# A change to a kernel

A Trainium2 kernel in Tile for eight cores. Each change is traced through the code before it is run; then its result is given, and at the end why.

## The inputs

From the reference program:

~~~python
D_MODEL = 1024
BATCH = 1
SEQ = 256
DEPTH = 1
N_HEADS = 16
HEAD_DIM = 64
ATTN_W = N_HEADS * HEAD_DIM
Q_BLOCK = 128
LRU_W = D_MODEL
N_LRU_BLOCKS = 16
LRU_BLOCK = LRU_W // N_LRU_BLOCKS
CONV_W = 4
LRU_C = 8.0
N_BRANCHES = 2
IN_COLS = 3 * ATTN_W + N_HEADS + 2 * LRU_W + N_BRANCHES * D_MODEL
SPLITS = (ATTN_W, 2 * ATTN_W, 3 * ATTN_W, 3 * ATTN_W + N_HEADS,
          3 * ATTN_W + N_HEADS + LRU_W, 3 * ATTN_W + N_HEADS + 2 * LRU_W)
N_EXPERTS = 32
TOP_K = 4
D_EXPERT = D_MODEL
SWIGLU_ALPHA = 1.702
SWIGLU_LIMIT = 7.0
EXPERT_BLOCK = 256
RMS_EPS = 1e-6
kernel_name = "hybrid_fox_rglru_moe_block"
_drawn_inputs = setup_float32
def setup_float32(seed: int = 0) -> dict:
    key = jax.random.key(0)
    ks = jax.random.split(key, 24)
    L, D, E, I = DEPTH, D_MODEL, N_EXPERTS, D_EXPERT
    nrm = lambda k, shape, s: jax.random.normal(k, shape, jnp.float32) * s
    u = jax.random.uniform(ks[9], (L, LRU_W), jnp.float32, 0.9, 0.999)
    p = u ** (1.0 / LRU_C)
    return {
        "x": nrm(ks[0], (BATCH, SEQ, D), 1.0),
        "norm1_scale": 1.0 + nrm(ks[1], (L, D), 0.02),
        "w_in": nrm(ks[2], (L, D, IN_COLS), D ** -0.5),
        "f_bias": 2.0 + nrm(ks[3], (L, N_HEADS), 0.5),
        "gate_bias": nrm(ks[4], (L, N_BRANCHES * D), 0.02),
        "conv_w": nrm(ks[5], (L, CONV_W, LRU_W), CONV_W ** -0.5),
        "conv_b": nrm(ks[6], (L, LRU_W), 0.02),
        "rg_wa": nrm(ks[7], (L, N_LRU_BLOCKS, LRU_BLOCK, LRU_BLOCK), LRU_BLOCK ** -0.5),
        "rg_ba": nrm(ks[8], (L, N_LRU_BLOCKS, LRU_BLOCK), 0.02),
        "rg_wx": nrm(ks[10], (L, N_LRU_BLOCKS, LRU_BLOCK, LRU_BLOCK), LRU_BLOCK ** -0.5),
        "rg_bx": nrm(ks[11], (L, N_LRU_BLOCKS, LRU_BLOCK), 0.02),
        "rg_lambda": jnp.log(p / (1.0 - p)),
        "w_attn_proj": nrm(ks[12], (L, ATTN_W, D), ATTN_W ** -0.5),
        "w_rec_proj": nrm(ks[13], (L, LRU_W, D), LRU_W ** -0.5),
        "w_out": nrm(ks[14], (L, D, D), D ** -0.5),
        "norm2_scale": 1.0 + nrm(ks[15], (L, D), 0.02),
        "router_w": nrm(ks[16], (L, D, E), D ** -0.5),
        "router_b": nrm(ks[17], (L, E), 0.01),
        "moe_w1": nrm(ks[18], (L, E, D, 2 * I), D ** -0.5),
        "moe_b1": nrm(ks[19], (L, E, 2 * I), 0.02),
        "moe_w2": nrm(ks[20], (L, E, I, D), I ** -0.5),
        "moe_b2": nrm(ks[21], (L, E, D), 0.02),
        "final_norm_scale": 1.0 + nrm(ks[22], (D,), 0.02),
    }
def setup_float32(seed=0):
    import zlib
    import numpy as np
    out = dict(_drawn_inputs(seed))
    spreads = {}
    factors = {'gate_bias': 10.237,
     'rg_ba': 15.421,
     'rg_bx': 10.443,
     'moe_b1': 5.281,
     'moe_b2': 6.088,
     'final_norm_scale': 22.706}
    for name, (base, spread) in spreads.items():
        noise = np.random.default_rng([zlib.crc32(name.encode()), seed]).standard_normal(out[name].shape)
        drawn = base * np.exp(spread * noise) if base else spread * noise
        out[name] = __import__('jax').numpy.asarray(drawn.astype(out[name].dtype))
    for name, factor in factors.items():
        out[name] = (out[name] * factor).astype(out[name].dtype)
    return out
def setup_inputs():
    return {k: jnp.asarray(v).astype(jnp.bfloat16) for k, v in setup_float32(0).items()}
~~~

## The kernel

This version passes the check below.

~~~python
import numpy as np
import concourse.bass as bass
import concourse.tile as tile
from concourse import mybir
from concourse.kernels.custom_comms.mesh import (
    tile_mesh_allgather_device,
    tile_mesh_alltoall_device,
)
ACT = mybir.ActivationFunctionType
ALU = mybir.AluOpType
AX = mybir.AxisListType
BF = mybir.dt.bfloat16
F32 = mybir.dt.float32
CORES = ("core_a", "core_b", "hbm")
G8 = [list(range(8))]
CAP = 64
LO = 64
REST = 256 - LO
HR = REST // 2
NW = 25
AHEAD = 1.5
SMALL = 20
EPS = 1e-6
def input_shard_spec():
    return {
        "f_bias": (None, CORES),
        "conv_w": (None, None, CORES),
        "conv_b": (None, CORES),
        "rg_wa": (None, CORES, None, None),
        "rg_ba": (None, CORES, None),
        "rg_wx": (None, CORES, None, None),
        "rg_bx": (None, CORES, None),
        "rg_lambda": (None, CORES),
        "w_attn_proj": (None, None, CORES),
        "w_rec_proj": (None, None, CORES),
        "w_out": (None, None, CORES),
        "router_w": (None, CORES, None),
        "moe_w1": (None, CORES, None, None),
        "moe_b1": (None, CORES, None),
        "moe_w2": (None, CORES, None, None),
        "moe_b2": (None, CORES, None),
    }
def _after(tc, ins, earlier):
    tc.add_manual_dep(ins.ins, earlier.ins.name,
                      mybir.DependencyInfo(mybir.DependencyClass.Sync, mybir.DependencyReason.DATA))
def kernel(tc, ins, outs):
    nc = tc.nc
    mm = nc.tensor.matmul
    act = nc.scalar.activation
    V = nc.vector
    G = nc.gpsimd
    ET = mybir.EngineType
    pid_v = nc.vector.partition_id()
    LNEXP = "natural_log_exp_and_others"
    with (
        tc.sbuf_pool(name="wpool", bufs=NW) as wpool,
        tc.sbuf_pool(name="cpool", bufs=1) as cp,
        tc.sbuf_pool(name="bpool", bufs=1) as bp,
    ):
        mixer = tc.sbuf_pool(name="mixer", bufs=1)
        sp = mixer.__enter__()
        ms = tc.manual_schedule(engines={ET.PE, ET.Activation, ET.DVE, ET.SP})
        ms.__enter__()
        x_ap = ins["x"][0]
        xt = sp.tile([128, 2, 1024], BF, name="xt", tag="t4a")
        for m in range(2):
            (nc.sync if m == 0 else nc.scalar).dma_start(out=xt[:, m, :], in_=x_ap[m * 128:m * 128 + 128, :])
        pid = nc.sync.partition_id()
        wproj = {}
        def load_proj(nm):
            t = bp.tile([128, 8, 128], BF, name=nm)
            nc.sync.dma_start(out=t[:], in_=ins[nm][0].rearrange("(p c) n -> p c n", c=8))
            wproj[nm] = t
        win_ap = ins["w_in"][0].rearrange("(c p) n -> p c n", p=128)
        win = {}
        def load_win(nm, off):
            t = sp.tile([128, 8, 128], BF, name=f"win_{nm}")
            nc.sync.dma_start(out=t[:], in_=win_ap[:, :, bass.ds(pid * 128 + off, 128)])
            win[nm] = t
        load_win("xr", 3088)
        pr0 = cp.tile([32, 128], BF, name="pr0")
        pr1 = cp.tile([32, 128], BF, name="pr1")
        pr2 = cp.tile([32, 128], BF, name="pr2")
        V.memset(pr0[:], 0.0)
        V.memset(pr1[:], 0.0)
        V.memset(pr2[:], 0.0)
        gb_ap = ins["gate_bias"][0].rearrange("(g c) -> g c", g=2)
        wf = sp.tile([128, 8, 2], BF, name="wf")
        nc.sync.dma_start(out=wf[:], in_=win_ap[:, :, bass.ds(pid * 2 + 3072, 2)])
        load_win("q", 0)
        load_win("k", 1024)
        load_win("v", 2048)
        load_win("yr", 4112)
        load_win("ga", 5136)
        load_win("gr", 6160)
        nc.sync.dma_start(out=pr2[8:10, :], in_=gb_ap[:, bass.ds(pid * 128, 128)])
        nc.sync.dma_start(out=pr2[10:11, :], in_=ins["norm2_scale"][:, bass.ds(pid * 128, 128)])
        for nm in ("w_attn_proj", "w_rec_proj", "w_out"):
            load_proj(nm)
        sm = nc.scalar.dma_start
        row = lambda ap: ap.rearrange("(o p) -> o p", o=1)
        sm(out=pr0[0:8, :], in_=ins["norm1_scale"][0].rearrange("(c p) -> c p", p=128))
        sm(out=pr0[15:16, :], in_=ins["rg_lambda"][:])
        sm(out=pr0[16:17, 0:2], in_=ins["f_bias"][:])
        nc.scalar.preload_act_table_set(LNEXP)
        wab = cp.tile([128, 2, 64], BF, name="wab")
        rw = cp.tile([128, 32], BF, name="rw")
        rb = cp.tile([1, 32], BF, name="rb")
        fs4 = cp.tile([4, 256], BF, name="fs4")
        b12 = cp.tile([128, 3072], BF, name="b12")
        ones_t = cp.tile([128, 128], BF, name="ones_t")
        ones = ones_t[:]
        V.memset(ones, 1.0)
        wz = cp.tile([128, 256], BF, name="wz")
        V.memset(wz[:], 0.0)
        onesf = sp.tile([2, 256], F32, name="onesf")
        V.memset(onesf[:], 1.0)
        nch = sp.tile([128, 256], BF, name="nch")
        V.memset(nch[:], 0.0)
        eps = cp.tile([128, 2], F32, name="eps")
        V.memset(eps[:, 0:1], EPS)
        V.memset(eps[:, 1:2], 1.0 + 1.2e-7)
        def ctile(nm, shape, dt=BF, fill=0.0):
            t = cp.tile(shape, dt, name=nm)
            G.memset(t[:], fill)
            return t
        def pick(ap, op, fill, base, pattern, cm):
            G.affine_select(out=ap, in_=ap, compare_op=op, fill=fill, base=base,
                            pattern=pattern, channel_multiplier=cm)
        ident = ctile("ident", [128, 128])[:]
        pick(ident, ALU.not_equal, 1.0, 0, [[-1, 128]], 1)
        cmask = ctile("cmask", [128, 128])[:]
        pick(cmask, ALU.is_ge, -1e30, 0, [[-1, 128]], 1)
        sel = ctile("sel", [128, 2, 128])
        lg_ = G.dma_start
        lg_(out=pr1[8:12, :], in_=ins["conv_w"][0])
        lg_(out=pr1[12:13, :], in_=ins["conv_b"][:])
        lg_(out=pr1[13:14, :], in_=row(ins["rg_ba"][0].rearrange("b j -> (b j)")))
        lg_(out=pr1[14:15, :], in_=row(ins["rg_bx"][0].rearrange("b j -> (b j)")))
        lg_(out=wab[:, 0, :], in_=ins["rg_wa"][0].rearrange("b i j -> (b i) j"))
        lg_(out=wab[:, 1, :], in_=ins["rg_wx"][0].rearrange("b i j -> (b i) j"))
        lg_(out=pr2[0:8, :], in_=ins["norm2_scale"][0].rearrange("(c p) -> c p", p=128))
        for h in range(2):
            for q in range(2):
                pick(sel[:, h, :], ALU.not_equal, 1.0, -(h + 32 * q), [[0, 128]], 1)
        identf = ctile("identf", [128, 128], F32)
        pick(identf[:], ALU.not_equal, 1.0, 0, [[-1, 128]], 1)
        utri = ctile("utri", [128, 128], BF, 1.0)[:]
        pick(utri, ALU.is_gt, 0.0, 0, [[1, 128]], -1)
        iot_t = cp.tile([128, CAP], BF, name="iot")
        G.iota(iot_t[:], pattern=[[1, CAP]], base=-256, channel_multiplier=0,
               allow_small_or_imprecise_dtypes=True)
        iot = iot_t[:]
        iot2 = cp.tile([128, REST], BF, name="iot2")
        G.iota(iot2[:], pattern=[[1, REST]], base=LO - 256, channel_multiplier=0,
               allow_small_or_imprecise_dtypes=True)
        ident8 = ctile("ident8", [128, 128])[:]
        pick(ident8, ALU.not_equal, 0.125, 0, [[-1, 128]], 1)
        b4f = ctile("b4f", [128, 32, 4], F32, 1.0)
        pick(b4f[:], ALU.is_ge, 0.0, 0, [[-4, 32], [0, 4]], 1)
        pick(b4f[:], ALU.is_ge, 0.0, 3, [[4, 32], [0, 4]], -1)
        b4f = b4f[:].rearrange("p a b -> p (a b)")
        hot4 = ctile("hot4", [4, 32, 4])
        pick(hot4[:], ALU.not_equal, 1.0, 0, [[0, 32], [1, 4]], -1)
        hot4 = hot4[:].rearrange("p a b -> p (a b)")
        s16 = ctile("s16", [128, 16])
        for r in range(8):
            pick(s16[:], ALU.not_equal, 1.0, -16 * r, [[-1, 16]], 1)
        wide = ctile("wide", [128, 576 + 516])
        for m in range(2):
            G.tensor_copy(wide[:, m * 576:m * 576 + 516].rearrange("p (q x) -> p q x", x=129)[:, :, 0:64:4],
                          s16[:].unsqueeze(1).to_broadcast([128, 4, 16]))
        lg_(out=rw[:], in_=ins["router_w"][0])
        lg_(out=rb[:], in_=ins["router_b"][:])
        lg_(out=fs4[:], in_=ins["final_norm_scale"][:].rearrange("(q c) -> q c", q=4))
        lg_(out=b12[0:128:32, 0:2048], in_=ins["moe_b1"][0])
        lg_(out=b12[0:128:32, 2048:3072], in_=ins["moe_b2"][0])
        w1t, w2t = {}, {}
        wq = []
        def wload(out, in_, size, gate=True):
            d = nc.sync.dma_start(out=out, in_=in_)
            if gate:
                queued = 0
                for earlier, n in reversed(wq):
                    if queued >= AHEAD:
                        _after(tc, d, earlier)
                        break
                    queued += n
            wq.append((d, size))
        def load_expert_tile(i):
            e, c = divmod(i, 12)
            small = i in seq[:SMALL]
            if c < 8:
                t = wpool.tile([128, 2048], BF, name=f"w1_{e}_{c}", tag="w")
                n = 2 if small else 1
                for h in range(n):
                    cols = slice(h * 2048 // n, (h + 1) * 2048 // n)
                    wload(t[:, cols], ins["moe_w1"][0, e, c * 128:c * 128 + 128, cols], 1 / n)
                w1t[e, c] = t
            else:
                cb = c - 8
                t = wpool.tile([128, 8, 256], BF, name=f"w2_{e}_{cb}", tag="w")
                w2_ap = ins["moe_w2"][0, e].rearrange("(k p) n -> p k n", p=128)
                cuts = [0, 4, 6, 8] if i == seq[-1] else [0, 4, 8] if small else [0, 8]
                for a, b in zip(cuts, cuts[1:]):
                    wload(t[:, a:b], w2_ap[:, a:b, cb * 256:cb * 256 + 256], (b - a) / 8,
                          gate=a == 0 or small)
                w2t[e, cb] = t
        seq = []
        for st, e in ((1, 0), (1, 1), (2, 0), (1, 2), (2, 1), (1, 3), (2, 2), (2, 3)):
            seq += [12 * e + c for c in (range(8) if st == 1 else range(8, 12))]
        for i in seq[:NW]:
            load_expert_tile(i)
        with tc.psum_pool(name="ps1", bufs=8) as ps:
            bank = lambda nm, shape, dt=F32: ps.tile(shape, dt, name=nm, tag="b")
            def warm(n):
                w = bank("warm", [128, 256])
                for _ in range(n):
                    mm(w[:], ones, wz[:], start=True, stop=True)
            warm(22)
            xo = bp.tile([128, 2, 128], BF, name="xo")
            st = sp.tile([128, 4], F32, name="st")
            sq = sp.tile([128, 1024], BF, name="sq", tag="s2a")
            act(sq[:], xt[:, 0, :], ACT.Square, accum_out=st[:, 0:1])
            sq2 = sp.tile([128, 1024], BF, name="sq2", tag="s2b")
            V.scalar_tensor_tensor(sq2[:], xt[:, 1, :], 1.0, xt[:, 1, :], ALU.mult, ALU.mult,
                                   accum_out=st[:, 1:2])
            V.tensor_copy(xo[:], xt[:, :, bass.ds(pid_v * 128, 128)])
            act(st[:, 2:4], st[:, 0:2], ACT.Ln, scale=1.0 / 1024, bias=eps[:, 0:1])
            act(st[:, 2:4], st[:, 2:4], ACT.Exp, scale=-0.5)
            xs = sp.tile([128, 2, 1024], BF, name="xs")
            for m in range(2):
                V.tensor_scalar(xs[:, m, :], xt[:, m, :], st[:, 2 + m:3 + m], None, ALU.mult)
            xnT = sp.tile([128, 8, 256], BF, name="xnT")
            tps = [bank(f"tp{cg}", [128, 4, 256], BF) for cg in range(2)]
            for c in range(8):
                for m in range(2):
                    nc.tensor.transpose(tps[c // 4][:, c % 4, m * 128:m * 128 + 128],
                                        xs[:, m, c * 128:c * 128 + 128], ident)
            pt0 = bank("pt0", [128, 32], BF)
            nc.tensor.transpose(pt0[:], pr0[:], ident[0:32, 0:32])
            pf = cp.tile([128, 32], F32, name="pf")
            V.tensor_copy(pf[:], pt0[:])
            V.tensor_tensor(xnT[:, 0:4, :], tps[0][:],
                            pf[:, 0:4].unsqueeze(2).to_broadcast([128, 4, 256]), ALU.mult)
            for c in range(4, 8):
                act(xnT[:, c, :], tps[1][:, c - 4, :], ACT.Copy, scale=pf[:, c:c + 1])
            nfb = cp.tile([2, 1], F32, name="nfb")
            V.tensor_scalar(nfb[:], pf[0:2, 16:17], -1.0, None, ALU.mult)
            lt = cp.tile([128, 4], F32, name="lt")
            lam = pf[:, 15:16]
            act(lt[:, 0:1], lam, ACT.Abs)
            act(lt[:, 1:2], lt[:, 0:1], ACT.Exp, scale=-1.0)
            act(lt[:, 1:2], lt[:, 1:2], ACT.Ln, bias=1.0)
            V.tensor_scalar(lt[:, 2:3], lam, -1.0, 0.0, ALU.mult, ALU.max)
            V.tensor_tensor(lt[:, 1:2], lt[:, 1:2], lt[:, 2:3], ALU.add)
            sp8 = cp.tile([128, 2], F32, name="sp8")
            V.tensor_scalar(sp8[:, 0:1], lt[:, 1:2], -8.0, None, ALU.mult)
            V.tensor_scalar(sp8[:, 1:2], lt[:, 1:2], -16.0, None, ALU.mult)
            def projT(nm, w, n):
                p = bank(f"p_{nm}", [n, 256])
                for c in range(8):
                    mm(p[:], w[:, c, :], xnT[:, c, :], start=c == 0, stop=c == 7)
                return p
            fl = lambda nm, shape=(128, 256): sp.tile(list(shape), F32, name=nm)
            pxr = projT("xr", win["xr"], 128)
            xp = sp.tile([128, 259], BF, name="xp")
            V.memset(xp[:, 0:3], 0.0)
            V.tensor_copy(xp[:, 3:259], pxr[:])
            pfg = projT("f", wf, 2)
            pt1 = bank("pt1", [128, 32], BF)
            nc.tensor.transpose(pt1[:], pr1[:], ident[0:32, 0:32])
            pc = cp.tile([128, 32], F32, name="pc")
            V.tensor_copy(pc[:], pt1[:])
            dw = cp.tile([128, 4, 128], BF, name="dw")
            for j in range(4):
                V.tensor_scalar(dw[:, j, :], ident, pc[:, 8 + j:9 + j], None, ALU.mult)
            pu = bank("pu", [128, 256])
            for j in range(4):
                mm(pu[:], dw[:, j, :], xp[:, j:j + 256], start=j == 0, stop=j == 3)
            z = sp.tile([2, 4, 256], F32, name="z", tag="t4a")
            act(z[:, 1, :], pfg[:], ACT.Abs, bias=pf[0:2, 16:17])
            act(z[:, 1, :], z[:, 1, :], ACT.Exp, scale=-1.0)
            act(z[:, 1, :], z[:, 1, :], ACT.Ln, bias=1.0)
            V.tensor_scalar(z[:, 2, :], pfg[:], -1.0, nfb[:], ALU.mult, ALU.add)
            u = sp.tile([128, 256], BF, name="u")
            V.tensor_scalar(u[:], pu[:], pc[:, 12:13], None, ALU.add)
            qT = sp.tile([128, 256], BF, name="qT")
            kT = sp.tile([128, 256], BF, name="kT")
            pq = projT("q", win["q"], 128)
            pri = bank("pri", [128, 2, 256])
            for g2 in range(2):
                for b in range(2):
                    bs = slice(b * 64, b * 64 + 64)
                    mm(pri[bs, g2, :], wab[bs, g2, :], u[bs, :], start=g2 == 0, stop=g2 == 1)
            act(qT[:], pq[:], ACT.Copy, scale=0.125)
            pk = projT("k", win["k"], 128)
            V.scalar_tensor_tensor(z[:, 1, :], z[:, 2, :], 0.0, z[:, 1, :], ALU.max, ALU.add)
            V.tensor_tensor_scan(z[:, 3, :], onesf[:], z[:, 1, :], 0.0, ALU.mult, ALU.add)
            V.tensor_copy(nch[0:2, :], z[:, 3, :])
            V.tensor_tensor(nch[32:34, :], z[:, 3, :], nch[0:2, :], ALU.subtract)
            zri = fl("zri", (128, 2, 256))
            for g2 in range(2):
                V.tensor_scalar(zri[:, g2, :], pri[:, g2, :], pc[:, 13 + g2:14 + g2], -80.0,
                                ALU.add, ALU.max)
            V.tensor_copy(kT[:], pk[:])
            act(zri[:], zri[:], ACT.Exp, scale=-1.0)
            act(zri[:], zri[:], ACT.Ln, bias=1.0)
            act(zri[:], zri[:], ACT.Exp, scale=-1.0)
            pay1 = bp.tile([128, 2, 256], BF, name="pay1")
            nmx = sp.tile([128, 4], F32, name="nmx")
            rsum = sp.tile([128, 8], F32, name="rsum")
            P = sp.tile([128, 2, 384], BF, name="P", tag="s2a")
            Pn = sp.tile([128, 2, 384], BF, name="Pn", tag="s2b")
            PT = sp.tile([128, 2, 384], BF, name="PT")
            s = [bank(f"s{h}", [128, 384]) for h in range(2)]
            def score(h, m):
                hs = slice(h * 64, h * 64 + 64)
                n = 128 * (m + 1)
                o = s[h][:, m * 128:m * 128 + n]
                mm(o, qT[hs, m * 128:m * 128 + 128], kT[hs, 0:n], start=True, stop=False)
                mm(o, sel[:, h, :], nch[:, 0:n], start=False, stop=False)
                mm(s[h][:, m * 256:m * 256 + 128], ident, cmask, start=False, stop=True)
                return o
            vt = sp.tile([128, 2, 128], BF, name="vt")
            pv = bank("pv", [128, 2, 128])
            av = bank("av", [128, 256])
            for h in range(2):
                for m in range(2):
                    score(h, m)
            for m in range(2):
                for c in range(8):
                    mm(pv[:, m, :], xnT[:, c, m * 128:m * 128 + 128], win["v"][:, c, :],
                       start=c == 0, stop=c == 7)
            a = fl("a")
            a2 = fl("a2")
            act(a2[:], zri[:, 0, :], ACT.Exp, scale=sp8[:, 1:2])
            act(a2[:], a2[:], ACT.Ln, scale=-1.0, bias=eps[:, 1:2])
            act(a2[:], a2[:], ACT.Exp, scale=0.5)
            act(a[:], zri[:, 0, :], ACT.Exp, scale=sp8[:, 0:1])
            bb = fl("bb")
            for i in range(4):
                h, m = divmod(i, 2)
                n = 128 * (m + 1)
                o = s[h][:, m * 128:m * 128 + n]
                V.tensor_reduce(nmx[:, i:i + 1], o, AX.X, ALU.max, negate=True)
            for i in range(4):
                h, m = divmod(i, 2)
                n = 128 * (m + 1)
                o = s[h][:, m * 128:m * 128 + n]
                act(P[:, h, m * 128:m * 128 + n], o, ACT.Exp, bias=nmx[:, i:i + 1],
                    accum_out=rsum[:, i:i + 1])
            V.tensor_tensor(bb[:], zri[:, 1, :], u[:], ALU.mult)
            V.tensor_copy(vt[:], pv[:])
            pyr = projT("yr", win["yr"], 128)
            y2 = fl("y2")
            act(y2[:], pyr[:], ACT.Square)
            for h in range(2):
                for m in range(2):
                    i = h * 2 + m
                    n = 128 * (m + 1)
                    V.reciprocal(rsum[:, 4 + i:5 + i], rsum[:, i:i + 1])
                    V.tensor_scalar(Pn[:, h, m * 128:m * 128 + n], P[:, h, m * 128:m * 128 + n],
                                    rsum[:, 4 + i:5 + i], None, ALU.mult)
            pts = []
            for h in range(2):
                pt = bank(f"pt{h}", [128, 384], BF)
                for j in range(3):
                    nc.tensor.transpose(pt[:, j * 128:j * 128 + 128], Pn[:, h, j * 128:j * 128 + 128], ident)
                pts.append(pt)
            V.memset(a2[:, 0:1], 1.0)
            V.tensor_tensor(bb[:], bb[:], a2[:], ALU.mult)
            for h in range(2):
                V.tensor_copy(PT[:, h, :], pts[h][:])
            for h in range(2):
                hs = slice(h * 64, h * 64 + 64)
                mm(av[hs, :], vt[:, 0, hs], PT[:, h, 0:256], start=True, stop=False)
                mm(av[hs, 128:256], vt[:, 1, hs], PT[:, h, 256:384], start=False, stop=True)
            V.tensor_scalar(y2[:], y2[:], 0.044715, 1.0, ALU.mult, ALU.add)
            V.tensor_tensor(y2[:], y2[:], pyr[:], ALU.mult)
            V.tensor_scalar(y2[:], y2[:], -50.0, None, ALU.max)
            act(y2[:], y2[:], ACT.Exp, scale=-2 * 0.7978845608028654)
            act(y2[:], y2[:], ACT.Ln, bias=1.0)
            act(y2[:], y2[:], ACT.Exp, scale=-1.0)
            h_ = fl("h_")
            V.tensor_tensor_scan(h_[:], a[:], bb[:], 0.0, ALU.mult, ALU.add)
            V.tensor_copy(pay1[:, 0, :], av[:])
            ag1 = [bp.tile([128, 8, 256], BF, name=f"ag1{i}", tag=("x0", "x3")[i]) for i in range(2)]
            tile_mesh_allgather_device(tc, ag1[0][:], pay1[:, 0, :], "R (a b) f -> S (R a) b f",
                                       {"b": 8}, replica_groups=G8, stream="ag10")
            V.tensor_tensor(y2[:], y2[:], pyr[:], ALU.mult)
            V.tensor_tensor(pay1[:, 1, :], h_[:], y2[:], ALU.mult)
            tile_mesh_allgather_device(tc, ag1[1][:], pay1[:, 1, :], "R (a b) f -> S (R a) b f",
                                       {"b": 8}, replica_groups=G8, stream="ag11")
            pt2 = bank("pt2", [128, 32], BF)
            nc.tensor.transpose(pt2[:], pr2[:], ident[0:32, 0:32])
            pg = cp.tile([128, 32], F32, name="pg")
            V.tensor_copy(pg[:], pt2[:])
            gt2 = bp.tile([128, 2, 256], F32, name="gt2")
            for i, nm in enumerate(("ga", "gr")):
                pgg = projT(nm, win[nm], 128)
                V.tensor_scalar(gt2[:, i, :], pgg[:], pg[:, 8 + i:9 + i], -80.0, ALU.add, ALU.max)
            act(gt2[:], gt2[:], ACT.Exp, scale=-1.0)
            act(gt2[:], gt2[:], ACT.Ln, bias=1.0)
            act(gt2[:], gt2[:], ACT.Exp, scale=-1.0)
            fsp = bank("fsp", [128, 256])
            mm(fsp[:], hot4, fs4[:], start=True, stop=True)
            fsc = cp.tile([128, 256], F32, name="fsc")
            V.tensor_copy(fsc[:], fsp[:])
            rbp = bank("rbp", [128, 32])
            mm(rbp[:], ones[0:1, :], rb[:], start=True, stop=True)
            rbb = cp.tile([128, 32], F32, name="rbb")
            V.tensor_copy(rbb[:], rbp[:])
            twos = cp.tile([128, 64], BF, name="twos")
            V.memset(twos[:], 2.0)
            warm(18)
            pa = bank("pa", [128, 256])
            prr = bank("prr", [128, 256])
            for r in range(8):
                mm(pa[:], wproj["w_attn_proj"][:, r, :], ag1[0][:, r, :], start=r == 0, stop=r == 7)
            for r in range(8):
                mm(prr[:], wproj["w_rec_proj"][:, r, :], ag1[1][:, r, :], start=r == 0, stop=r == 7)
            mg = bp.tile([128, 256], BF, name="mg")
            V.tensor_tensor(gt2[:, 0, :], gt2[:, 0, :], pa[:], ALU.mult)
            V.tensor_tensor(gt2[:, 1, :], gt2[:, 1, :], prr[:], ALU.mult)
            V.tensor_tensor(mg[:], gt2[:, 0, :], gt2[:, 1, :], ALU.add)
            mixer.__exit__(None, None, None)
            post = tc.sbuf_pool(name="post", bufs=1, reuse_waits="tile")
            sp = post.__enter__()
            ag2 = bp.tile([128, 8, 256], BF, name="ag2", tag="x2")
            tile_mesh_allgather_device(tc, ag2[:], mg[:], "R (a b) f -> S (R a) b f",
                                       {"b": 8}, replica_groups=G8, stream="ag2")
            warm(30)
            px = bank("px", [128, 2, 128])
            for m in range(2):
                for r in range(8):
                    mm(px[:, m, :], ag2[:, r, m * 128:m * 128 + 128], wproj["w_out"][:, r, :],
                       start=r == 0, stop=r == 7)
            x1 = bp.tile([128, 2, 128], F32, name="x1")
            V.tensor_tensor(x1[:], px[:], xo[:], ALU.add)
            pxT = bank("pxT", [128, 2, 128])
            for m in range(2):
                nc.tensor.transpose(pxT[:, m, :], x1[:, m, :], identf[:])
            pay3 = sp.tile([128, 194], F32, name="pay3")
            act(pay3[:, 0:128].bitcast(BF).rearrange("p (m d) -> p m d", m=2), x1[:], ACT.Copy)
            lp = pay3[:, 128:194].rearrange("p (m k) -> p m k", m=2)
            xh = sp.tile([128, 2, 2, 128], BF, name="xh")
            xsc = sp.tile([128, 2, 128], F32, name="xsc")
            act(xh[:, 0], pxT[:], ACT.Copy, scale=pg[:, 10:11])
            V.tensor_scalar(xsc[:], pxT[:], pg[:, 10:11], None, ALU.mult)
            V.tensor_tensor(xh[:, 1], xsc[:], xh[:, 0], ALU.subtract)
            plg = bank("plg", [128, 2, 32])
            for m in range(2):
                for k in range(2):
                    mm(plg[:, m, :], xh[:, k, m, :], rw[:], start=k == 0, stop=k == 1)
            sqj = sp.tile([128, 2, 128], F32, name="sqj")
            for m in range(2):
                act(sqj[:, m, :], x1[:, m, :], ACT.Square, accum_out=lp[:, m, 32:33])
            V.tensor_copy(lp[:, :, 0:32], plg[:])
            ag3 = bp.tile([128, 8, 194], F32, name="ag3")
            ag3x = ag3[:, :, 0:128].bitcast(BF)
            tile_mesh_allgather_device(tc, ag3[:], pay3[:], "R p f -> S p R f", replica_groups=G8, stream="ag3")
            warm(50)
            ag3l = ag3[:, :, 128:194].rearrange("p r (m k) -> p m k r", m=2)
            ls = sp.tile([128, 2, 33], F32, name="ls")
            V.tensor_reduce(ls[:, :, 32:33], ag3l[:, :, 32:33, :], AX.X, ALU.add)
            rs2 = sp.tile([128, 2], F32, name="rs2")
            act(rs2[:].unsqueeze(2), ls[:, :, 32:33], ACT.Ln, scale=1.0 / 1024, bias=eps[:, 0:1])
            act(rs2[:], rs2[:], ACT.Exp, scale=-0.5)
            V.tensor_reduce(ls[:, :, 0:32], ag3l[:, :, 0:32, :], AX.X, ALU.add)
            xn2 = sp.tile([128, 2, 1024], BF, name="xn2")
            lg = sp.tile([128, 2, 32], F32, name="lg")
            mx = sp.tile([128, 2, 8], F32, name="mx")
            nmx2 = sp.tile([128, 2], F32, name="nmx2")
            ee = sp.tile([128, 2, 32], F32, name="ee")
            gs = sp.tile([128, 4], F32, name="gs")
            mk4 = sp.tile([128, 2, 4], BF, name="mk4")
            g4 = sp.tile([128, 2, 4], F32, name="g4")
            me = [bass.ds(pid_v * 4, 4)]
            for m in range(2):
                act(xn2[:, m, :].rearrange("p (r d) -> p r d", r=8),
                    ag3x[:, :, m * 128:m * 128 + 128], ACT.Copy, scale=rs2[:, m:m + 1])
            for m in range(2):
                V.scalar_tensor_tensor(lg[:, m, :], ls[:, m, 0:32], rs2[:, m:m + 1], rbb[:],
                                       ALU.mult, ALU.add)
                V.max(mx[:, m, :], lg[:, m, :])
                V.tensor_scalar(mk4[:, m, :], lg[:, m, me[0]], mx[:, m, 3:4], None, ALU.is_ge)
            pp = bank("pp", [128, 2, 4])
            mm(pp[:, 0, :], utri, mk4[:, 0, :], start=True, stop=True)
            mm(pp[:, 1, :], utri, mk4[:, 1, :], start=True, stop=False)
            mm(pp[:, 1, :], ones, mk4[:, 0, :], start=False, stop=True)
            V.tensor_scalar(nmx2[:].unsqueeze(2), mx[:, :, 0:1], -1.0, None, ALU.mult)
            for m in range(2):
                act(ee[:, m, :], lg[:, m, :], ACT.Exp, bias=nmx2[:, m:m + 1])
            nc.scalar.preload_act_table_set("exp_and_others")
            pcnt = bank("pcnt", [128, 4])
            for m in range(2):
                mm(pcnt[:], ones, mk4[:, m, :], start=m == 0, stop=m == 1)
            warm(7)
            cnt = cp.tile([128, 1], mybir.dt.int32, name="cnt")
            V.tensor_reduce(cnt[:], pcnt[:], AX.X, ALU.max)
            vv = sp.tile([128, 2, 4], BF, name="vv")
            V.scalar_tensor_tensor(vv[:], mk4[:], -256.0, pp[:], ALU.mult, ALU.add)
            S = sp.tile([128, 2, 4, CAP], BF, name="S")
            SG = sp.tile([128, 2, 4, 2, CAP], BF, name="SG")
            for m in range(2):
                V.tensor_tensor(S[:, m], iot.unsqueeze(1).to_broadcast([128, 4, CAP]),
                                vv[:, m, :].unsqueeze(2).to_broadcast([128, 4, CAP]), ALU.is_equal)
            xeT = sp.tile([128, 8, 4 * CAP], BF, name="xeT")
            xgs = [bank(f"xg{cg}", [128, 2, 256]) for cg in range(4)]
            for cg in range(4):
                for c2 in range(2):
                    c = cg * 2 + c2
                    for m in range(2):
                        mm(xgs[cg][:, c2, :], xn2[:, m, c * 128:c * 128 + 128],
                           S[:, m].rearrange("p e j -> p (e j)"), start=m == 0, stop=m == 1)
                if cg % 2 == 0:
                    V.tensor_tensor(xeT[:, cg * 2:cg * 2 + 2, :], xgs[cg][:],
                                    pg[:, cg * 2:cg * 2 + 2].unsqueeze(2).to_broadcast([128, 2, 256]),
                                    ALU.mult)
                else:
                    for c2 in range(2):
                        c = cg * 2 + c2
                        act(xeT[:, c, :], xgs[cg][:, c2, :], ACT.Copy, scale=pg[:, c:c + 1])
            mask = sp.tile([128, 2, 32], F32, name="mask")
            for m in range(2):
                V.tensor_scalar(mask[:, m, :], lg[:, m, :], mx[:, m, 3:4], None, ALU.is_ge)
                V.scalar_tensor_tensor(ee[:, m, :], ee[:, m, :], 1.0, mask[:, m, :], ALU.mult, ALU.mult,
                                       accum_out=gs[:, m:m + 1])
            V.reciprocal(gs[:, 2:4], gs[:, 0:2])
            V.tensor_scalar(gs[:, 2:4], gs[:, 2:4], 0.5, None, ALU.mult)
            for m in range(2):
                V.tensor_scalar(g4[:, m, :], ee[:, m, me[0]], gs[:, 2 + m:3 + m], None, ALU.mult)
            for m in range(2):
                for d in range(2):
                    V.tensor_tensor(SG[:, m, :, d, :], S[:, m],
                                    g4[:, m, :].unsqueeze(2).to_broadcast([128, 4, CAP]), ALU.mult)
        for i in seq[NW:]:
            load_expert_tile(i)
        GT = sp.tile([128, 2, 4, 128], BF, name="GT")
        rcv = bp.tile([128, 4, 2, 256], BF, name="rcv")
        agf = bp.tile([128, 8, 256], BF, name="agf", tag="x0")
        fo = bp.tile([128, 256], BF, name="fo")
        with (
            tc.psum_pool(name="psh", bufs=1, reuse_waits="tile") as psh,
            tc.psum_pool(name="psy", bufs=2, reuse_waits="tile") as psy,
            tc.psum_pool(name="psa", bufs=1, reuse_waits="tile") as psa,
            tc.sbuf_pool(name="hp", bufs=2) as hp,
            tc.sbuf_pool(name="fb", bufs=1) as fb,
        ):
            acc, accT = {}, {}
            acch = sp.tile([128, 2, 2, 2, 256], BF, name="acch")
            for hf in range(2):
                for cp2 in range(2):
                    t = psa.tile([128, 2, 2, 128], F32, name=f"acc{hf}{cp2}")
                    for m in range(2):
                        mm(t[:, :, m, :], ident8, ag3x[:, 2 * cp2 + hf:8:4, m * 128:m * 128 + 128],
                           start=m == 0, stop=False)
                    accT[hf, cp2] = t
                    for k in range(2):
                        acc[hf, cp2 + 2 * k] = t[:, k]
            st = {}
            def overflow(e):
                es = slice(32 * e, 32 * e + 1)
                F = lambda nm, shape, dt=BF: fb.tile(shape, dt, name=nm)
                cst = F("cst", [128, REST + HR])
                V.memset(cst[:, 0:REST], 1.0)
                V.memset(cst[:, REST:], 2.0)
                So, SGo = F("So", [128, 2, REST]), F("SGo", [128, 2, REST])
                for m in range(2):
                    V.tensor_tensor(So[:, m], iot2[:], vv[:, m, e:e + 1].to_broadcast([128, REST]), ALU.is_equal)
                    V.tensor_scalar(SGo[:, m], So[:, m], g4[:, m, e:e + 1], None, ALU.mult)
                xo_ = F("xo_", [128, 8, REST])
                for cg in range(4):
                    p = psy.tile([128, 2, REST], F32, name="y")
                    for c2 in range(2):
                        c = cg * 2 + c2
                        for m in range(2):
                            mm(p[:, c2], xn2[:, m, c * 128:c * 128 + 128], So[:, m], start=m == 0, stop=m == 1)
                    V.tensor_tensor(xo_[:, cg * 2:cg * 2 + 2], p[:],
                                    pg[:, cg * 2:cg * 2 + 2].unsqueeze(2).to_broadcast([128, 2, REST]), ALU.mult)
                GTo = F("GTo", [HR, 2, 2, 128])
                p = psy.tile([128, 2, 2, 128], BF, name="y")
                for h in range(2):
                    for m in range(2):
                        nc.tensor.transpose(p[0:HR, h, m], SGo[:, m, h * HR:h * HR + HR], ident)
                V.tensor_copy(GTo[:], p[0:HR])
                aco = F("aco", [128, 8, REST])
                w1_ap = ins["moe_w1"][0, e].rearrange("(c p) n -> p c n", p=128)
                w2_ap = ins["moe_w2"][0, e].rearrange("(k p) n -> p k n", p=128)
                for q in range(4):
                    hs = []
                    for i in range(2):
                        w = bp.tile([128, 8, 256], BF, name=f"wo{i}", tag=f"x{2 + i}")
                        G.dma_start(out=w[:], in_=w1_ap[:, :, i * 1024 + q * 256:i * 1024 + q * 256 + 256])
                        p = psh.tile([128, 2, REST], F32, name=("hg", "hl")[i])
                        for n in range(2):
                            o = i * 1024 + q * 256 + n * 128
                            mm(p[:, n], b12[es, o:o + 128], cst[es, 0:REST], start=n == 0, stop=False)
                        for c in range(8):
                            for n in range(2):
                                mm(p[:, n], w[:, c, n * 128:n * 128 + 128], xo_[:, c], start=False,
                                   stop=c == 7 and n == 1)
                        hs.append(p)
                    go, to, lo = F("go", [128, 2, REST]), F("to", [128, 2, REST]), F("lo", [128, 2, REST])
                    V.tensor_scalar(go[:], hs[0][:], 7.0, None, ALU.min)
                    act(to[:], go[:], ACT.Tanh, scale=0.851)
                    V.tensor_scalar(lo[:], hs[1][:], 7.0, -7.0, ALU.min, ALU.max)
                    V.scalar_tensor_tensor(go[:], to[:], 1.0, go[:], ALU.add, ALU.mult)
                    V.scalar_tensor_tensor(aco[:, 2 * q:2 * q + 2], lo[:], 1.0, go[:], ALU.add, ALU.mult)
                for cb in range(4):
                    w = bp.tile([128, 8, 256], BF, name=f"wo{cb % 2}", tag=f"x{2 + cb % 2}")
                    G.dma_start(out=w[:], in_=w2_ap[:, :, cb * 256:cb * 256 + 256])
                    for h in range(2):
                        p = psy.tile([128, 256], F32, name="y")
                        mm(p[0:HR, :], cst[es, REST:], b12[es, 2048 + cb * 256:2304 + cb * 256],
                           start=True, stop=False)
                        for k in range(8):
                            mm(p[0:HR, :], aco[:, k, h * HR:h * HR + HR], w[:, k, :], start=False, stop=k == 7)
                        yo = F("yo", [HR, 256])
                        V.tensor_copy(yo[:], p[0:HR])
                        for hf in range(2):
                            for m in range(2):
                                mm(acc[hf, cb][:, m, :], GTo[:, h, m, :], yo[:, hf * 128:hf * 128 + 128],
                                   start=False, stop=False)
            def up(e, after_first=None):
                es = slice(32 * e, 32 * e + 1)
                hg = psh.tile([128, 8, CAP], F32, name="hg")
                hl = psh.tile([128, 8, CAP], F32, name="hl")
                for n in range(16):
                    o = (hg if n < 8 else hl)[:, n % 8, :]
                    mm(o, b12[es, n * 128:n * 128 + 128], ones[es, 0:CAP], start=n % 8 == 0, stop=False)
                w = None
                for c in range(8):
                    if w is not None:
                        for _ in range(2):
                            mm(w[:, 0:256], ones, wz[:], start=True, stop=True)
                    for n in range(16):
                        o = (hg if n < 8 else hl)[:, n % 8, :]
                        mm(o, w1t[e, c][:, n * 128:n * 128 + 128], xeT[:, c, e * CAP:(e + 1) * CAP],
                           start=False, stop=c == 7 and n % 8 == 7)
                    if c == 0 and after_first is not None:
                        after_first()
                st[e] = (hg, hl)
            def swiglu(e):
                hg, hl = st[e]
                g, t, l, ac = (hp.tile([128, 8, CAP], BF, name=nm) for nm in ("g", "t", "l", "ac"))
                hv = [slice(0, 4), slice(4, 8)]
                def s0():
                    for v in hv:
                        V.tensor_scalar(g[:, v], hg[:, v], 7.0, None, ALU.min)
                        act(t[:, v], g[:, v], ACT.Tanh, scale=0.851)
                    if e == 3:
                        nc.scalar.preload_act_table_set(LNEXP)
                def s1():
                    for v in hv:
                        V.tensor_scalar(l[:, v], hl[:, v], 7.0, -7.0, ALU.min, ALU.max)
                def s2(v):
                    V.scalar_tensor_tensor(g[:, v], t[:, v], 1.0, g[:, v], ALU.add, ALU.mult)
                    V.scalar_tensor_tensor(ac[:, v], l[:, v], 1.0, g[:, v], ALU.add, ALU.mult)
                st[e] = ac
                return [s0, s1, lambda: s2(hv[0]), lambda: s2(hv[1])]
            def opened(cb):
                for hf in range(2):
                    mm(acc[hf, cb].rearrange("p m d -> p (m d)"), ident, acch[:, cb % 2, hf, cb // 2],
                       start=True, stop=False)
            def combine(e, cb, ys, fresh=True):
                if e == 3 and fresh:
                    opened(cb)
                for hf in range(2):
                    for m in range(2):
                        hs = slice(hf * 64, hf * 64 + 64)
                        mm(acc[hf, cb][:, m, :], GT[hs, m, e, :], ys[hs, cb, :],
                           start=False, stop=(e == 3 or e == 2 and cb >= 2) and m == 1)
                if e == 2 and cb >= 2:
                    for hf in range(2):
                        cp_ = V.tensor_copy if hf == 0 else (lambda o, i: act(o, i, ACT.Copy))
                        cp_(acch[:, cb % 2, hf], accT[hf, cb % 2][:].rearrange("p k m d -> p k (m d)"))
                if e < 3:
                    return
                V.tensor_copy(accb[:, cb, :, 0:128], acc[0, cb])
                act(accb[:, cb, :, 128:256], acc[1, cb], ACT.Copy)
                tile_mesh_alltoall_device(tc, rcv[:, cb], accb[:, cb],
                                          "R (S p) m c -> S (R p) m c", {"p": 16},
                                          replica_groups=G8, stream=f"a2a{cb}")
            def down(e, steps=(), after_first=None):
                es = slice(32 * e, 32 * e + 1)
                ac = st[e]
                ys = hp.tile([128, 4, 128], BF, name="ys")
                for cb in range(4):
                    if steps:
                        steps[cb]()
                    y = psy.tile([128, 512], F32, name="y")
                    if e == 2 and cb > 0 or e == 3 and cb < 3:
                        for _ in range(2 if e == 2 else 1 if cb < 1 else 0):
                            mm(y[:, 256:512], ones, wz[:], start=True, stop=True)
                    if e == 3 and cb == 1:
                        combine(e, 0, ys)
                    if e == 3 and cb == 2:
                        opened(1)
                        opened(2)
                        combine(e, 1, ys, False)
                    for hf in range(2):
                        mm(y[hf * 64:hf * 64 + 64, 0:128], twos[es, :],
                           b12[es, 2048 + cb * 256 + hf * 128:2176 + cb * 256 + hf * 128],
                           start=True, stop=False)
                    for k in range(8):
                        if e == 3 and cb == 3 and k == 4:
                            combine(e, cb - 1, ys, False)
                        for hf in range(2):
                            mm(y[hf * 64:hf * 64 + 64, 0:128], ac[:, k, :],
                               w2t[e, cb][:, k, hf * 128:hf * 128 + 128], start=False, stop=k == 7)
                    if e == 3 and cb == 3:
                        act(ys[:, cb, :], y[:, 0:128], ACT.Copy)
                    else:
                        V.tensor_copy(ys[:, cb, :], y[:, 0:128])
                    if cb > 0 and e < 3:
                        combine(e, cb - 1, ys)
                    elif cb == 0 and after_first is not None:
                        after_first()
                return lambda: combine(e, 3, ys)
            accb = bp.tile([128, 4, 2, 256], BF, name="accb", tag="x3")
            up(0)
            for step in swiglu(0):
                step()
            for m in range(2):
                gt = psy.tile([128, 4, 128], BF, name="y")
                for e2 in range(4):
                    nc.tensor.transpose(gt[:, e2, :], SG[:, m, e2].rearrange("p d j -> p (d j)"), ident)
                V.tensor_copy(GT[:, m], gt[:])
            up(1)
            last = None
            for e in range(3):
                last = down(e, swiglu(e + 1))
                if e == 0:
                    most = nc.values_load(cnt[0:1, 0:1], engines=[ET.PE, ET.Activation, ET.DVE, ET.Pool],
                                          min_val=0, max_val=256)
                    with tc.If(most > LO):
                        for x in range(4):
                            overflow(x)
                if e < 2:
                    up(e + 2, last)
            down(3, after_first=last)()
            res = psy.tile([128, 256], F32, name="y")
            for cb in range(4):
                for m in range(2):
                    g = m * 4 + cb
                    mm(res[:], wide[:, g * 128:g * 128 + 128], rcv[:, cb, m, :],
                       start=cb == 0 and m == 0, stop=cb == 3 and m == 1)
            fs = sp.tile([128, 4], F32, name="fst")
            fsq = sp.tile([128, 256], BF, name="fsq")
            act(fsq[:], res[:], ACT.Square, accum_out=fs[:, 0:1])
            resf = sp.tile([128, 256], F32, name="resf")
            V.tensor_tensor(resf[:], res[:], fsc[:], ALU.mult)
            pn = psy.tile([128, 1], F32, name="y")
            mm(pn[:], b4f, fs[:, 0:1], start=True, stop=True)
            act(fs[:, 1:2], pn[:], ACT.Ln, scale=1.0 / 1024, bias=eps[:, 0:1])
            act(fs[:, 1:2], fs[:, 1:2], ACT.Exp, scale=-0.5)
            V.tensor_scalar(fo[0:64], resf[0:64], fs[0:64, 1:2], None, ALU.mult)
            act(fo[64:128], resf[64:128], ACT.Copy, scale=fs[64:128, 1:2])
            for g in range(4):
                h32 = slice(g * 32, g * 32 + 32)
                tile_mesh_allgather_device(tc, agf[h32], fo[h32], "R p f -> S p R f", replica_groups=G8,
                                           stream=f"agf{g}")
            for g in range(4):
                m, h = divmod(g, 2)
                rows = outs[0][0, m * 128:m * 128 + 128, :].rearrange("(s p) (q c) -> (p q) s c", s=8, q=4)
                nc.sync.dma_start(out=rows[h * 32:h * 32 + 32], in_=agf[g * 32:g * 32 + 32])
            ms.__exit__(None, None, None)
        post.__exit__(None, None, None)
~~~

## The check

Each version is built for the chip and then run in the instruction-level simulator with its race detector on. The run must end, and the outputs must be finite and agree with the reference within bounds. A version can fail by a data race, a semaphore race, a deadlock, NaN or inf, wrong values, a read of memory that it has not written, or a refusal by the build. The simulator fills memory that was never written with NaN and refuses most reads of bytes that still belong to an earlier tile. Tile gives a tile its slot at its first write; tiles of one tag take their slots in the order in which the code first writes them, while other ready work may be reordered; a deadlock over slots is found when the kernel is built. The race detector takes semaphore waits and drains, with what follows from them, as order. Queue order serves between TensorE's matmuls and transposes, except in the row-tile case below; on another engine it does not order a compute instruction's write after an earlier compute instruction's read, whatever the distance. It also counts as data races, when nothing orders them, two engines on one PSUM bank and 32-partition quadrant, reads included; two matmuls from different row tiles of one tiling mode into one bank and quadrant; and two Pool instructions in which different Q7 cores both read or both write the same 16 partitions, the cores being counted from each operand's start partition. A wait on an engine's compute instruction covers its earlier compute instructions. Most reads of SBUF or PSUM bytes last written under another tensor's name are refused, padding included.

## Change 1, to the kernel above

~~~diff
--- before.py
+++ after.py
@@ -749,13 +749,12 @@
                        start=cb == 0 and m == 0, stop=cb == 3 and m == 1)
             fs = sp.tile([128, 4], F32, name="fst")
             fsq = sp.tile([128, 256], BF, name="fsq")
-            act(fsq[:], res[:], ACT.Square, accum_out=fs[:, 0:1])
+            act(fsq[:], res[:], ACT.Square, scale=1.0 / 32, accum_out=fs[:, 0:1])
             resf = sp.tile([128, 256], F32, name="resf")
             V.tensor_tensor(resf[:], res[:], fsc[:], ALU.mult)
             pn = psy.tile([128, 1], F32, name="y")
             mm(pn[:], b4f, fs[:, 0:1], start=True, stop=True)
-            act(fs[:, 1:2], pn[:], ACT.Ln, scale=1.0 / 1024, bias=eps[:, 0:1])
-            act(fs[:, 1:2], fs[:, 1:2], ACT.Exp, scale=-0.5)
+            G.tensor_scalar(fs[:, 1:2], pn[:], EPS, -0.5, ALU.add, ALU.pow)
             V.tensor_scalar(fo[0:64], resf[0:64], fs[0:64, 1:2], None, ALU.mult)
             act(fo[64:128], resf[64:128], ACT.Copy, scale=fs[64:128, 1:2])
             for g in range(4):
~~~

### Trace

1. The diff, in order.
   - Hunk line 1: the `Square` activation of `res` gains `scale=1.0 / 32`. It still reads the PSUM tile `res` (psy, tag "y"), writes `fsq`, and accumulates into `fs[:, 0:1]`.
   - Hunk line 2: the two activations `Ln` and `Exp` on `fs[:, 1:2]` are removed. In their place stands `G.tensor_scalar(fs[:, 1:2], pn[:], EPS, -0.5, ALU.add, ALU.pow)`, with `G = nc.gpsimd`. It reads `pn` and writes `fs[:, 1:2]`, one column of an SBUF F32 tile.
   - No tag, pool, shape or index changes.

2. Arithmetic of the scaled square. ACTIVATE computes func(scale * in + bias), so each element becomes (x/32)^2 = x^2/1024. The accumulator holds the sum over 256 columns of x^2/1024 per partition. 1/32 is a power of two, so the scaling is exact in fp32. Before, the sum of x^2 was scaled by 1/1024 inside the `Ln`. Does the factor survive the matmul? `mm(pn[:], b4f, fs[:, 0:1])` adds the four partitions of each group of four, since `b4f` is block ones of 4 by 4. For partition 0 this is rows 0 to 3, for partition 65 rows 64 to 67, for partition 127 rows 124 to 127. Hence `pn` holds the mean square over 4 * 256 = 1024 columns. The value agrees with the earlier one before the epsilon.

3. Arithmetic of the new instruction. (pn + 1e-6)^(-0.5) equals exp(-0.5 * ln(pn + 1e-6)), where `eps[:, 0:1]` was set to EPS. The numbers match, and a mean square is non-negative, so no NaN would arise from the power. `fsq` is not read afterwards, so its changed contents matter nowhere.

4. Where do the operands of the new instruction live? `pn = psy.tile([128, 1], F32, name="y")`, and `psy` is opened by `tc.psum_pool(name="psy", bufs=2, reuse_waits="tile")`. So `pn[:]` is a PSUM address. The output `fs` comes from `sp`, which is the `post` SBUF pool by this point, and is legal for any of the engines that write SBUF. The input is the question: may GpSimd read PSUM? The Trainium skill's page "PSUM — Partial Sum Buffer" gives GpSimdE neither read nor write of PSUM, and says that any GpSimd operation with a PSUM operand fails the back end's verifier with "GPSIMD Instructions cannot access PSUM". The engine here is explicit, `G`, not an engine-agnostic call that could be routed elsewhere, so nothing moves the read to VectorE or ScalarE.

5. Does any other use of `G` in the passing code touch PSUM, which would contradict that? `G.memset`, `G.affine_select`, `G.iota` and `G.tensor_copy(wide..., s16...)` work on tiles of `cp`, all SBUF. `G.dma_start` in the prologue goes to `pr1`, `wab`, `pr2`, `rw`, `rb`, `fs4` and `b12`, and in `overflow` to `wo0` and `wo1` of `bp`, again SBUF. None has a PSUM operand. The copies out of PSUM, such as `V.tensor_copy(GT[:, m], gt[:])` and `act(ys[:, cb, :], ...)`, sit on VectorE and ScalarE. The new line is the only GpSimd instruction naming a PSUM tile.

6. Ordering around the change. `ms` lists PE, Activation, DVE and SP; Pool is outside the manual schedule. The new instruction depends on the matmul into `pn`, and both `V.tensor_scalar(fo[0:64], ...)` and `act(fo[64:128], ...)` read `fs[:, 1:2]`. Tile records those as read-after-write and inserts the semaphores, so the removed ACT instructions take no needed wait with them. The slot of `pn` is the second of the two "y" slots while `res` keeps the other; that is unchanged. A race or a deadlock does not follow from these lines.

7. Act tables. With `Ln` and `Exp` gone, `preload_act_table_set(LNEXP)` in `swiglu(3)` still serves `Square` and `Copy`, which are cheap filler present in every set. This place closes.

8. Weighing. The arithmetic is equivalent and the ordering is kept, but step 4 leaves a PSUM operand on GpSimd, which holds on every schedule and is found before anything runs. The forecast is a refusal by the build at `G.tensor_scalar(fs[:, 1:2], pn[:], ...)`.

Verdict before the run: the build refuses it (chance of passing: 3 in 100).

### Result

The version was refused by the build.

~~~text
AssertionError: tensor_scalar on nc.gpsimd: op0=add and op1=pow must each be one of bypass, add, subtract, mult, max, min, is_equal, is_gt, is_ge, is_le, is_lt, the Pool engine's TENSOR_SCALAR op set (neuron-cc: NCC_IXCG966 "Instruction engine check failed (Pool)"; a bit-vector op pair is a Vector-engine-only form there, NCC_IBIR766). not_equal and the bit-vector ops run on nc.vector.tensor_scalar; divide, pow, mod and abs_max on neither engine's tensor_scalar
~~~

## Why change 1 failed

Another version passed the same check. Against the failing version:

~~~diff
--- before.py
+++ after.py
@@ -651,7 +651,7 @@
                         V.tensor_scalar(g[:, v], hg[:, v], 7.0, None, ALU.min)
                         act(t[:, v], g[:, v], ACT.Tanh, scale=0.851)
                     if e == 3:
-                        nc.scalar.preload_act_table_set(LNEXP)
+                        nc.scalar.preload_act_table_set("sqrt_and_others")
                 def s1():
                     for v in hv:
                         V.tensor_scalar(l[:, v], hl[:, v], 7.0, -7.0, ALU.min, ALU.max)
@@ -749,14 +749,14 @@
                        start=cb == 0 and m == 0, stop=cb == 3 and m == 1)
             fs = sp.tile([128, 4], F32, name="fst")
             fsq = sp.tile([128, 256], BF, name="fsq")
-            act(fsq[:], res[:], ACT.Square, scale=1.0 / 32, accum_out=fs[:, 0:1])
+            act(fsq[:], res[:], ACT.Square, accum_out=fs[:, 0:1])
             resf = sp.tile([128, 256], F32, name="resf")
             V.tensor_tensor(resf[:], res[:], fsc[:], ALU.mult)
             pn = psy.tile([128, 1], F32, name="y")
             mm(pn[:], b4f, fs[:, 0:1], start=True, stop=True)
-            G.tensor_scalar(fs[:, 1:2], pn[:], EPS, -0.5, ALU.add, ALU.pow)
-            V.tensor_scalar(fo[0:64], resf[0:64], fs[0:64, 1:2], None, ALU.mult)
-            act(fo[64:128], resf[64:128], ACT.Copy, scale=fs[64:128, 1:2])
+            act(fs[:, 1:2], pn[:], ACT.Sqrt, scale=1.0 / 1024, bias=eps[:, 0:1])
+            V.reciprocal(fs[:, 1:2], fs[:, 1:2])
+            V.tensor_scalar(fo[:], resf[:], fs[:, 1:2], None, ALU.mult)
             for g in range(4):
                 h32 = slice(g * 32, g * 32 + 32)
                 tile_mesh_allgather_device(tc, agf[h32], fo[h32], "R p f -> S p R f", replica_groups=G8,
~~~

The message names the operation pair, not the PSUM operand. The added line `G.tensor_scalar(fs[:, 1:2], pn[:], EPS, -0.5, ALU.add, ALU.pow)` passes `op1=pow` on `nc.gpsimd`. The builder asserts that both ops belong to the Pool engine's TENSOR_SCALAR set: bypass, add, subtract, mult, max, min and the five comparisons is_equal, is_gt, is_ge, is_le, is_lt. `add` is in the set and `pow` is not, so the assertion fires. The message adds that `pow` runs on neither engine's tensor_scalar. That rule comes from the message.

The same line holds a second illegality: `pn` is allocated from `psy`, a `tc.psum_pool`, and the Trainium skill's PSUM page says GpSimd cannot access PSUM and that the back end's verifier rejects such an operand. The build stopped at the op check, so the PSUM refusal of this line is not run.

The repair removes the line. `act(fs[:, 1:2], pn[:], ACT.Sqrt, scale=1.0 / 1024, bias=eps[:, 0:1])` puts the PSUM read on ScalarE and `V.reciprocal(fs[:, 1:2], fs[:, 1:2])` finishes the inverse root on SBUF. Both faults are cured, not silenced. The `Square` line loses its 1/32 because the 1/1024 returns in the `Sqrt` scale.

On a chip. The build refuses this version, so no program exists and nothing reaches a chip.

The trace in hindsight. The forecast was right in outcome, by a cause the message does not give: step 4 decided it on the PSUM operand, while the build stopped at `pow`. Step 3 treated `ALU.pow` only as arithmetic ("The numbers match") and never asked whether the engine has the op; steps 4 and 8 likewise leave it out. Step 4's PSUM fault is supported by the PSUM page and the passing version does not have it, but no run shows its message. Step 6's "is the second of the two "y" slots" rests on a count that was not made. Step 7's statement that `Square` is cheap filler present in every set is unsupported: the Trainium skill's ScalarE page lists relu, copy, identity and abs as the filler, and does not name square among them. No statement in the arithmetic of step 2 is false: 256 columns times 4 partitions is 1024. The result leaves the ordering claims of step 6 untested.

To carry over. When an instruction is moved to another engine, check both its ALU ops against that engine's allowed set and the memory of each operand; here `pow` and the PSUM tile `pn` were each illegal for `G.tensor_scalar`.
